# A change to a kernel

A Trainium2 kernel in Tile. Each change is traced through the code before it is run; then its result is given, and at the end why.

## The inputs

From the reference program:

~~~python
D_MODEL = 2048
BATCH = 1
SEQ = 256
DEPTH = 2
HEAD_DIM = 128
ROPE_THETA = 10000.0
BLOCK_Q = 128
EPS = 1e-6
NEG_INF = -1e30
A_HEADS = 8
A_KV_HEADS = 2
IDX_HEADS = 16
IDX_DIM = 128
IDX_TOPK = 256
CONV_CH = 1024
CONV_WIDTH = 31
C_HEADS = 8
N_BRANCH = 3
A_WIDTH = A_HEADS * HEAD_DIM
A_KV_WIDTH = A_KV_HEADS * HEAD_DIM
C_WIDTH = C_HEADS * HEAD_DIM
SPLITS = (A_WIDTH, A_KV_WIDTH, A_KV_WIDTH, A_WIDTH,
          IDX_HEADS * IDX_DIM, IDX_DIM, IDX_HEADS,
          2 * CONV_CH, CONV_CH,
          C_WIDTH, C_WIDTH, C_WIDTH, C_WIDTH,
          N_BRANCH * D_MODEL)
IN_WIDTH = sum(SPLITS)
kernel_name = "hybrid_dsa_conformer_stickbreak_block"
_drawn_inputs = setup_inputs
def setup_inputs(seed: int = 0) -> dict:
    key = jax.random.key(seed)
    ks = jax.random.split(key, 14)
    f32 = jnp.float32
    nrm = lambda k, shape, scale: jax.random.normal(k, shape, f32) * scale
    return {
        "x": nrm(ks[0], (BATCH, SEQ, D_MODEL), 1.0),
        "norm_w": 1.0 + nrm(ks[1], (DEPTH, D_MODEL), 0.02),
        "w_in": nrm(ks[2], (DEPTH, D_MODEL, IN_WIDTH), D_MODEL ** -0.5),
        "conv_w": nrm(ks[3], (DEPTH, CONV_WIDTH, 1, CONV_CH), CONV_WIDTH ** -0.5),
        "conv_b": nrm(ks[4], (DEPTH, CONV_CH), 0.01),
        "conv_ln_w": 1.0 + nrm(ks[5], (DEPTH, CONV_CH), 0.02),
        "conv_ln_b": nrm(ks[6], (DEPTH, CONV_CH), 0.01),
        "w_a_out": nrm(ks[7], (DEPTH, A_WIDTH, D_MODEL), A_WIDTH ** -0.5),
        "w_b_out": nrm(ks[8], (DEPTH, CONV_CH, D_MODEL), CONV_CH ** -0.5),
        "w_c_out": nrm(ks[9], (DEPTH, C_WIDTH, D_MODEL), C_WIDTH ** -0.5),
        "w_out": nrm(ks[10], (DEPTH, D_MODEL, D_MODEL), (2.0 * D_MODEL) ** -0.5),
        "final_norm_w": 1.0 + nrm(ks[11], (D_MODEL,), 0.02),
    }
def setup_inputs(seed=0):
    import zlib
    import numpy as np
    out = dict(_drawn_inputs(seed))
    spreads = {}
    factors = {'norm_w': 4.499, 'conv_b': 8.0, 'conv_ln_w': 8.0, 'conv_ln_b': 8.0, 'final_norm_w': 2.91}
    for name, (base, spread) in spreads.items():
        noise = np.random.default_rng([zlib.crc32(name.encode()), seed]).standard_normal(out[name].shape)
        drawn = base * np.exp(spread * noise) if base else spread * noise
        out[name] = __import__('jax').numpy.asarray(drawn.astype(out[name].dtype))
    for name, factor in factors.items():
        out[name] = (out[name] * factor).astype(out[name].dtype)
    return out
~~~

## The kernel

This version passes the check below. Parts that the changes do not touch are left out, as marked.

~~~python
from contextlib import ExitStack, contextmanager, nullcontext
from functools import partial
import concourse.bass as bass
import concourse.tile as tile
from concourse import mybir
from concourse._compat import with_exitstack
F32 = mybir.dt.float32
F32R = mybir.dt.float32r
AF = mybir.ActivationFunctionType
ALU = mybir.AluOpType
AX = mybir.AxisListType
P = 128
S = 256
NT = S // P
D = 2048
KD = D // P
CW = 1024
KC = CW // P
DEPTH = 2
NH = 8
NIH = 16
# ... lines 22 to 27 stand in the diff
EPS = 1e-6
NEG = -1e30
TAKEN = -3e38
SCALE = float(128 ** -0.5)
WI_SCALE = float(16 ** -0.5 * 128 ** -0.5)
O_QA, O_KA, O_VA, O_ZA = 0, 1024, 1280, 1536
O_QI, O_KI, O_WI = 2560, 4608, 4736
O_UA, O_UG, O_ZB = 4752, 5776, 6800
O_QC, O_KC, O_VC, O_ZC, O_G = 7824, 8848, 9872, 10896, 11920
# ... lines 37 to 41 left out
def trunk(ctx: ExitStack, tc: tile.TileContext, x, w_in, xt, w_a, w_b, w_c, w_out,
# ... lines 43 to 45 left out
    wp = ctx.enter_context(tc.tile_pool(name="weights", bufs=1))
    sp = ctx.enter_context(tc.tile_pool(name="slots", bufs=1))
    tp = ctx.enter_context(tc.tile_pool(name="temps", bufs=1))
    dp = ctx.enter_context(tc.tile_pool(name="scratch", bufs=1, space=bass.MemoryType.DRAM))
    ap = ctx.enter_context(tc.tile_pool(name="acc", bufs=2, space=bass.MemoryType.PSUM))
    mp = ctx.enter_context(tc.tile_pool(name="mm", bufs=2, space=bass.MemoryType.PSUM))
# ... lines 52 to 59 stand in the diff
    eps = cp.tile([P, 1], F32, name="eps")
    nc.vector.memset(eps, EPS)
    ident = cst[:, C_ID:C_ID + P]
    upper = cst[:, C_UP:C_UP + P]
# ... lines 64 to 68 left out
    cos1, sin1 = cst[:, C_COS:C_COS + S], cst[:, C_SIN:C_SIN + S]
    cos2, sin2 = heads(cos1, 2), heads(sin1, 2)
    uid = [0]
    def nm(s):
# ... lines 73 to 79 stand in the diff
        return b[k // KC][:, k % KC, :]
    def parts(n):
        return [slot(F32R).rearrange("p (k w) t -> p k w t", w=2) for _ in range(n // 4)]
    class Lazy(list):
        def __init__(self, n, make):
            super().__init__([None] * n)
            self.make = make
        def __getitem__(self, i):
            if super().__getitem__(i) is None:
                self[i] = self.make()
            return super().__getitem__(i)
    def part(b, i, k, n=1, ts=slice(0, S)):
        return b[k // 4][:, k % 4:k % 4 + n, i, ts]
    def hi(b, k, n=1, ts=slice(0, S)):
        return part(b, 0, k, n, ts)
    def lo(b, k, n=1, ts=slice(0, S)):
        return part(b, 1, k, n, ts)
    def split_at(b, k, n, src, ts=slice(0, S)):
        split(hi(b, k, n, ts), lo(b, k, n, ts), src)
    def mm_tile():
        return mp.tile([P, 1024], F32, tag="mm", name=nm("mm"))
    def acc_tile():
        return ap.tile([P, 512], F32, tag="acc", bufs=4, name=nm("acc"))
    def t4():
        return tp.tile([P, 1024], F32, tag="t4", bufs=4, name=nm("t4"))
    def ev():
        return tp.tile([P, 512], F32, tag="ev", bufs=3, name=nm("ev"))
    def small(w=16, bufs=8):
        return tp.tile([P, w], F32, tag=f"sm{w}", bufs=bufs, name=nm("sm"))
    waiting = []
    count = [0]
    stages = []
    def advance(e):
        try:
            e[1] = count[0] + next(e[0])
        except StopIteration:
            stages.remove(e)
# ... lines 117 to 123 stand in the diff
            try:
                e[0] = count[0] + next(e[1])
            except StopIteration:
                pending.remove(e)
    def settle():
        while pending:
            step_on(pending[0])
    def background(mm):
        while pending and pending[0][0] <= count[0]:
# ... lines 133 to 139 stand in the diff
        stages.append([gen, 0])
    def finish():
        while stages:
            advance(stages[0])
    hold = [False]
    def drain(after):
# ... lines 146 to 159 stand in the diff
    newest = [None]
# ... lines 161 to 167 stand in the diff
        with tc.high_priority():
            o = 0
            for c0, c in segs:
                src = w[k0 * P:(k0 + kn) * P, c0:c0 + c].rearrange("(k p) c -> p k c", p=P)
                if count[0] == 1:
# ... lines 173 to 184 left out
    def high(u):
        with tc.high_priority():
            newest_parts[0] = nc.scalar.copy(u[1], u[0])
    def low(u):
        with tc.high_priority():
            newest_parts[1] = sub = nc.vector.tensor_sub(u[2], u[0], u[1].bitcast(F32))
        drain(sub)
# ... lines 192 to 196 left out
    def mult(o, lhsT, rhs, start, stop):
        newest[0] = nc.tensor.matmul(o, lhsT, rhs, start=start, stop=stop, skip_group_check=True)
        return newest[0]
    def chunk_T(w, c0, n, act, nk):
        nf = n // P
        acc = [acc_tile() for _ in range(nf)]
        ku = min(8, 1024 // n)
        for k0 in range(0, nk, ku):
# ... lines 205 to 231 left out
    def turned(srcs, use, later=LATER, tmp=None):
        n = len(srcs)
        if tmp is None:
            tmp = tp.tile([P, n * 512], F32, tag="zt", bufs=1, name=nm("zt"))
        c = srcs[0].shape[1]
        z = away([v.rearrange("p (k e) -> p k e", e=P) for v in srcs], tmp[:, :n * c])
        def rest():
            y = tp.tile([P, n * 512], F32, tag="zy", bufs=1, name=nm("zy"))
            y = y[:, :n * c].rearrange("p (u k i) -> p u k i", u=n * 4, i=32)
            back(z, y)
            yield later - 2
            yield from use(y)
        pending.append([count[0] + 2, rest()])
    def by_feature(y):
        return y.rearrange("p u k i -> p k u i")
    def blocks(v):
        return v.rearrange("p k (u i) -> p k u i", i=32)
    def chunk_F(w, c0, act, nk, use, later=LATER):
        turned(chunk_N(w, [(c0, 512)], act, nk), use, later)
# ... lines 251 to 261 left out
    def chunk_first(act, units, accs=None, ks=(0, KD)):
        acc = accs or token_accs()
        for k0 in range(*ks, 2):
# ... lines 265 to 277 left out
    def token_products(accs, n, w_, act, k0, ku, nk, ts):
        for i, j in ((0, 0), (1, 0), (0, 1)):
            for t, acc in zip(ts, accs):
                for k in range(ku):
                    a = part(act, i, k0 + k, 1, slice(t * P, (t + 1) * P))[:, 0, :]
                    mm = mult(acc[:, :n], a, w_[j][:, k, :], k0 + k == 0 and i == 0 and j == 0,
                              k0 + k == nk - 1 and j == 1)
        return mm
    def token_accs():
        return [acc_tile() for _ in range(NT)]
    def wide_accs():
        mm = mm_tile()
        return [mm[:, t * 512:(t + 1) * 512] for t in range(NT)]
    def chunk_N(w, segs, act, nk, ku=2, accs=None, ks=None):
        n = sum(c for _, c in segs)
        if accs is None:
            accs = token_accs()
# ... lines 295 to 350 stand in the diff
            buf = small(8)[:, :4 * w_]
        m, r, a, b = (buf[:, i * w_:(i + 1) * w_] for i in range(4))
        with tc.high_priority(offset=URGENT):
            nc.scalar.activation(r, ssum, AF.Sqrt, scale=1.0 / n, bias=eps)
            nc.vector.tensor_scalar(m, ssum, 1.0 / n, EPS, op0=ALU.mult, op1=ALU.add)
            nc.vector.reciprocal(r, r)
            nc.vector.tensor_mul(a, r, r)
            nc.vector.scalar_tensor_tensor(b, m, -0.5, a, op0=ALU.mult, op1=ALU.mult)
            nc.vector.scalar_tensor_tensor(r, b, 1.5, r, op0=ALU.add, op1=ALU.mult)
        return r
# ... lines 361 to 365 left out
        with tc.high_priority(offset=URGENT):
# ... lines 367 to 371 left out
    def split(h, l, src):
        nc.scalar.copy(h, src)
        nc.vector.tensor_sub(l, src, h.bitcast(F32))
    def pair(n):
        return tuple(tp.tile([P, n], F32R, tag=t, bufs=1, name=nm(t)) for t in ("ph", "pl"))
# ... lines 377 to 387 left out
    def rope(acc, *dsts):
# ... lines 389 to 391 left out
        with tc.high_priority():
# ... lines 393 to 398 left out
            for dst in dsts:
                two = isinstance(dst, tuple)
                e = o + (dst[0] if two else dst).shape[2]
                if two:
                    nc.vector.tensor_add(a3[:, :, o:e], a3[:, :, o:e], s3[:, :, o:e])
                    split(*dst, a3[:, :, o:e])
                else:
                    nc.vector.tensor_add(dst, a3[:, :, o:e], s3[:, :, o:e])
                o = e
    def sigmoid_of(y):
# ... lines 409 to 425 stand in the diff
        if q == 0:
            nc.vector.tensor_scalar(o, yT[:, c, 0:S], wq, pr[:, P_CB + c:P_CB + c + 1], op0=ALU.mult, op1=ALU.add)
        else:
            nc.vector.scalar_tensor_tensor(o, yT[:, c, q:q + S], wq, o, op0=ALU.mult, op1=ALU.add)
    def x_squares(xc, ssq, q, ts, offset=URGENT):
        n = xc[0].shape[-1]
        sq = ev()
        with tc.high_priority(offset=offset):
# ... lines 434 to 443 left out
        with tc.high_priority(offset=URGENT):
# ... lines 445 to 447 left out
    def next_x():
        return Lazy(KD // KC, slot), Lazy(KD // 4, lambda: parts(4)[0])
    xn = next_x()
    def load_x(k, n=2):
        with tc.high_priority(offset=URGENT), queued():
            first[0] = nc.sync.dma_start(xn[0][k // KC][:, k % KC:k % KC + n, :], xt[:, C_ID + k * S:C_ID + (k + n) * S].rearrange("p (k t) -> p k t", t=S))
    with tc.high_priority(offset=URGENT), queued():
        first[0] = nc.sync.dma_start(x0n, xt[:, :C_ID + S])
    load_x(1, 1)
    ssq = None
    for layer in range(DEPTH):
# ... lines 459 to 463 left out
        hx = parts(KD)
# ... lines 465 to 467 left out
        with tc.manual_schedule(engines={nc.vector.engine}), ExitStack() as order:
            def scale_x(i):
# ... lines 470 to 473 left out
                else:
                    for j in range(2):
                        nc.vector.scalar_tensor_tensor(xs[:, j, :], x_at(k + j), nw[:, k + j:k + j + 1], rb,
                                                       op0=ALU.mult, op1=ALU.mult)
                nc.scalar.copy(hi(hx, k, 2), xs)
            def low_x(i):
                k = i * 2
                xs = xT[k // KC][:, k % KC:k % KC + 2, :]
# ... lines 482 to 488 stand in the diff
            sgs = [ev() for _ in range(2)]
            def follow(k0):
                u = k0 // 2 - (layer == 0)
# ... lines 492 to 508 left out
            def load(n=1):
                for _ in range(n):
                    if todo:
                        loaded.append(load_unit(w, *todo.pop(0)))
            def convert(n=1):
                for _ in range(n):
                    if loaded:
                        u = loaded.pop(0)
                        high(u)
                        low(u)
                        ready.append(u)
# ... lines 520 to 611 left out
            def early(k0):
# ... lines 613 to 616 left out
            def start_1(k0):
                if k0 == 6:
                    state["r"] = rsqrt_mean(ssq_total(ssq), D)
                    state["dg"] = diag_cols(state["r"])
                return advance_units(k0)
# ... lines 622 to 629 stand in the diff
                    if units is follow:
                        order.close()
                    chunk_first(ux, units, both[c], r_)
            else:
                order.close()
                ga, ua = both = token_accs(), token_accs()
# ... lines 636 to 642 left out
        yT = sp.tile([P, KC, S + PAD], F32, tag="yT", bufs=1, name=nm("yT"))
        nc.vector.memset(yT[:, :, 0:PAD], 0.0)
        cv = slot()
        def taps(j, yT=yT, cv=cv, pr=pr):
# ... lines 647 to 651 left out
            while ops:
                n = 1 + (len(waiting) % 3 > 0)
                waiting.append([4, ops[:n]])
                ops = ops[n:]
        def use_u(j, y, yT=yT):
# ... lines 657 to 675 left out
        ks = slot(F32R)
# ... lines 677 to 780 left out
        def index(qi=qi, ki=ki, wi=wi, bias=bias, indexed=indexed):
# ... lines 782 to 812 left out
        qcT = slot()
        def use_q(h, y, qcT=qcT):
# ... lines 815 to 819 left out
        def attend(t, cs, qaT=qaT, roped=roped, kaT=kaT, qk=qk, va=va, bias=bias, attended=attended):
# ... lines 821 to 823 left out
            while True:
                wait = roped.get(cs[-1] * 4, count[0]) + (3 if t else 12) - count[0]
# ... lines 826 to 887 left out
        ga = parts(KC)
# ... lines 889 to 901 left out
        stuck = []
        def stick(h0, stuck=stuck, qcT=qcT, kcT=kcT, vcr=vcr, diag=diag):
# ... lines 904 to 915 left out
            for h in range(4):
                nc.tensor.matmul(pss[h // 2][:, 512 + h % 2 * P:512 + (h % 2 + 1) * P], kcT[:, h0 + h, P:S],
                                 qcT[:, h0 + h, P:S], start=True, stop=True)
            pairs = []
# ... lines 920 to 926 stand in the diff
                nc.vector.scalar_tensor_tensor(lb[:, :768], ps[:, :768], 0.0, nk[:, :768],
                                               op0=ALU.min, op1=ALU.subtract)
                nc.vector.scalar_tensor_tensor(nk[:, :768], ps[:, :768], 0.0, nk[:, :768],
                                               op0=ALU.max, op1=ALU.add)
# ... lines 931 to 973 left out
            stuck.extend([h0 // 4] * NT)
            yield 1
        def sticks(stick=stick):
            for h0 in range(0, NH, 4):
# ... lines 978 to 984 stand in the diff
        def summed_parts(ps, vs):
# ... lines 986 to 1081 stand in the diff
            if layer == 0:
                nc.sync.dma_start(xc, xin[:, :, c0:c0 + n])
            else:
                nc.sync.dma_start(xc, x1[:, :, c0:c0 + n].rearrange("t p d -> p t d"))
            return xc
        def emit_x(xc, accs, q, c0, ts):
            n = xc.shape[-1]
            with tc.high_priority(offset=URGENT):
                for a_, t in zip(accs, ts):
                    nc.vector.tensor_add(xc[:, t, :], a_, xc[:, t, :])
            if last:
                sq = ev()
# ... lines 1094 to 1100 stand in the diff
                       t4() if q == 1 else None)
        def store_x(xc, c0):
# ... lines 1103 to 1145 stand in the diff
        with tc.high_priority(offset=URGENT):
            nc.vector.reduce_sum(known, ssq[:, :, :3], axis=AX.X)
            nc.vector.tensor_scalar(half, known, -0.5 / D, -0.5 * EPS, op0=ALU.mult, op1=ALU.add)
# ... lines 1149 to 1155 stand in the diff
            unit(w_out[layer], KC + k0, 2, [(c0, n)], dst=(oh[k0 // 4][:, ks, :], ol[k0 // 4][:, ks, :]))
        for t in range(NT):
            m, r, b = (small(1) for _ in range(3))
            kn, hf, ss = known[:, t:t + 1], half[:, t:t + 1], ssq[:, t, 3:4]
# ... lines 1160 to 1163 left out
            else:
                token_products([accs[t]], n, (oh[0], ol[0]), mx, KC, 4, KD, [t])
                token_products([accs[t]], n, (oh[1], ol[1]), mx, KC + 4, 2, KD - 2, [t])
                with tc.high_priority(offset=URGENT):
# ... lines 1168 to 1174 stand in the diff
                            mult(pt[:, :256], part(mx, i, KD - 2 + k, 1, slice(t * P, (t + 1) * P))[:, 0, :],
                                 v[1][:, 2 + k, js], q == 0 and k == 0, q == 2 and k == 1)
                    with tc.high_priority(offset=URGENT):
# ... lines 1178 to 1188 stand in the diff
                nc.vector.reciprocal(r, r)
                nc.vector.tensor_scalar(b, r, r, m, op0=ALU.mult, op1=ALU.mult)
                nc.vector.scalar_tensor_tensor(r, b, 1.5, r, op0=ALU.add, op1=ALU.mult)
                for j0, j1, eng in ((0, 256, nc.sync), (1536, D, nc.scalar), (256, 896, nc.sync), (896, 1536, nc.sync)):
                    js = slice(j0, j1)
# ... lines 1194 to 1215 left out
def kernel(x, norm_w, w_in, conv_w, conv_b, conv_ln_w, conv_ln_b, w_a_out, w_b_out, w_c_out, w_out,
# ... lines 1217 to 1225 left out
    ins = {
        "x": np.asarray(x).reshape(S, D), "w_in": w_in,
        "xt": np.concatenate([col(norm_w, KD).reshape(P, -1),
# ... lines 1229 to 1235 stand in the diff
        arrays[f"in_{name}_dram"] = a
        args.append(nc.dram_tensor(f"in_{name}_dram", a.shape, mybir.dt.from_np(a.dtype), kind="ExternalInput").ap())
    args.append(nc.dram_tensor("out_0_dram", (S, D), F32, kind="ExternalOutput").ap())
# ... lines 1239 to 1242 left out
~~~

## The check

Each version is built for the chip and then run in the instruction-level simulator with its race detector on. The run must end, and the outputs must be finite and agree with the reference within bounds. A version can fail by a data race, a semaphore race, a deadlock, NaN or inf, wrong values, a read of memory that it has not written, or a refusal by the build. The simulator fills memory that was never written with NaN and refuses most reads of bytes that still belong to an earlier tile. Tile gives a tile its slot at its first write; tiles of one tag take their slots in the order in which the code first writes them, while other ready work may be reordered; a deadlock over slots is found when the kernel is built.

## Change 1, to the kernel above

~~~diff
--- before.py
+++ after.py
@@ -22,6 +22,9 @@
 TOPK = 64
 TAPS = 31
 PRE = 2
+RAWS = 5
+PARTS = 2
+LOADS = 4
 LATER = 10
 URGENT = 10 ** 6
 PAD = TAPS - 1
@@ -52,8 +55,11 @@
     cst = cp.tile([P, C_END], F32, name="cst")
     xin = x.rearrange("(t p) d -> p t d", p=P)
     first = [None]
+    fixed = [False]
+    def issue_after(ins):
+        return nullcontext() if fixed[0] else tc.issue_after(ins)
     def queued():
-        return tc.issue_after(first[0].ins) if first[0] is not None else nullcontext()
+        return issue_after(first[0].ins) if first[0] is not None else nullcontext()
     x0n = cp.tile([P, C_ID + S], F32, name="x0n")
     idle = tp.tile([P, P], F32, tag="dg", bufs=1, name="idle")
     nc.vector.memset(idle, 0.0)
@@ -73,7 +79,7 @@
         uid[0] += 1
         return f"{s}_{uid[0]}"
     def slot(dt=F32):
-        return sp.tile([P, KC, S], dt, tag="s8", bufs=12, name=nm("s8"))
+        return sp.tile([P, KC, S], dt, tag="s8", bufs=13, name=nm("s8"))
     def big():
         return [slot(), slot()]
     def at(b, k):
@@ -117,7 +123,7 @@
     pending = []
     @contextmanager
     def behind():
-        with tc.high_priority(), tc.issue_after(newest_parts[0].ins), tc.issue_after(newest_parts[1].ins):
+        with tc.high_priority(), issue_after(newest_parts[0].ins), issue_after(newest_parts[1].ins):
             yield
     def step_on(e):
         with behind():
@@ -133,7 +139,7 @@
             step_on(pending[0])
         for e in stages[:2]:
             if e[1] <= count[0]:
-                with tc.issue_after(mm.ins):
+                with issue_after(mm.ins):
                     advance(e)
                 break
     def start(gen):
@@ -146,14 +152,14 @@
         if hold[0]:
             return
         while waiting and waiting[0][0] <= 0:
-            with tc.issue_after(after.ins):
+            with issue_after(after.ins):
                 for f in waiting.pop(0)[1]:
                     f()
             break
         for it in waiting:
             it[0] -= 1
     def flush():
-        with tc.issue_after(newest_parts[1].ins):
+        with issue_after(newest_parts[1].ins):
             while waiting:
                 for f in waiting.pop(0)[1]:
                     f()
@@ -161,7 +167,7 @@
     newest_parts = [None, None]
     def load_unit(w, k0, kn, segs, dst=None):
         n = sum(c for _, c in segs)
-        raw = wp.tile([P, kn, n], F32, tag="raw", bufs=4, name=nm("raw"))
+        raw = wp.tile([P, kn, n], F32, tag="raw", bufs=RAWS, name=nm("raw"))
         if dst is None:
             dst = (wp.tile([P, kn, n], F32R, tag=t, bufs=3, name=nm(t)) for t in ("wh", "wl"))
         count[0] += 1
@@ -295,56 +301,159 @@
         for k0 in range(*(ks or (0, nk)), ku):
             background(token_products(accs, n, unit(w, k0, ku, segs), act, k0, ku, nk, range(NT)))
         return accs
-    def seven(w, c0, act, sums, banks):
-        X, Y, Z, W = banks
-        raw = {}
-        keep = slot().rearrange("p (k a) t -> p k (a t)", a=2)
-        V, R5, U1, U2 = (keep[:, i, :] for i in range(4))
-        def fetch(*names):
-            for b in names:
-                k, n = ((0, 0), (0, 1), (1, 0), (1, 1))[("B11", "B12", "B21", "B22").index(b)]
-                raw[b] = slot().rearrange("p (k a) t -> p k (a t)", a=2)
-                src = w[k * 512:(k + 1) * 512, c0 + n * 512:c0 + (n + 1) * 512].rearrange("(k p) c -> p k c", p=P)
-                with tc.high_priority():
-                    nc.sync.dma_start(raw[b], src)
-        def minus(dst, a, b):
-            with tc.high_priority():
-                nc.vector.tensor_sub(raw[dst], raw[a], raw[b])
-        def product(b, a, k0, t, bank, start):
-            ts = slice(t * P, (t + 1) * P)
+    def pieces(n):
+        v = tp.tile([P, 512], F32R, tag="ev", bufs=3, name=nm("ev"))
+        return v[:, :n], v[:, 256:256 + n]
+    class Step:
+        def __init__(self, load, mm, cost=1.0, late=False):
+            self.load, self.mm, self.cost, self.late = load, mm, cost, late
+            self.raw = self.parts = None
+            self.events = []
+        def at(self, offset, f, early=False):
+            self.events.append((offset, early, f))
+            return self
+    def source(w, k0, kn, c0, n=512):
+        return w[k0 * P:(k0 + kn) * P, c0:c0 + n].rearrange("(k p) c -> p k c", p=P)
+    def raw_unit(w, k0, c0):
+        raw = wp.tile([P, 2, 512], F32, tag="raw", bufs=RAWS, name=nm("raw"))
+        nc.sync.dma_start(raw, source(w, k0, 2, c0))
+        return raw
+    def plain(w, k0, c0, act, banks, start, stop, nk=2):
+        st = Step(lambda: raw_unit(w, k0, c0), None)
+        def mm(w_):
+            for i, j in ((0, 0), (1, 0), (0, 1)):
+                for t, bank in enumerate(banks()):
+                    for k in range(2):
+                        a = part(act, i, k0 + k, 1, slice(t * P, (t + 1) * P))[:, 0, :]
+                        m = mult(bank, a, w_[j][:, k, :], start and i + j + k == 0, stop and j == 1 and k == 1)
+            return m
+        st.mm = mm
+        return st
+    def once(make):
+        kept = []
+        def get():
+            if not kept:
+                kept.append(make())
+            return kept[0]
+        return get
+    def chunk_steps(w, c0, act, nk, done, banks=None, ks=None, delay=1):
+        banks = once(banks or token_accs)
+        ks = ks or range(0, nk, 2)
+        steps = [plain(w, k0, c0, act, banks, k0 == ks[0], k0 == ks[-1]) for k0 in ks]
+        steps[-1].at(delay, lambda: done(banks()))
+        return steps
+    class Seven:
+        def __init__(self, w, c0, act, sums, added=()):
+            self.banks = banks = {}
+            self.steps = {}
+            def bank(n):
+                if n not in banks:
+                    banks[n] = acc_tile()
+                return banks[n]
+            self.bank = bank
+            def block(k, n, h):
+                return source(w, k * 4 + h * 2, 2, c0 + n * 512)
+            twos = {}
+            def two(h):
+                g = "pl" if h else "ph"
+                twos[h] = tp.tile([P, 1024], F32, tag=g, bufs=1, name=nm(g)).rearrange("p (k c) -> p k c", k=2)
+                nc.sync.dma_start(twos[h], block(0, 1, h))
+            def more(h, k, n):
+                nc.gpsimd.dma_start(twos[h], block(k, n, h), accum_op=ALU.add)
+            fourth = {}
+            def four(h):
+                fourth[h] = raw_unit(w, 4 + h * 2, c0 + 512)
+            def plus(h):
+                nc.vector.tensor_add(twos[h], twos[h], fourth[h])
+            third = {}
+            def three(h):
+                third[h] = wp.tile([P, 2, 512], F32, tag="raw", bufs=RAWS, name=nm("raw"))
+                nc.sync.dma_start(third[h], block(0, 1, h))
+            def and_more(h):
+                nc.gpsimd.dma_start(third[h], block(1, 1, h), accum_op=ALU.add)
+            def product(name, a, k0, t, to, start, load, late=False):
+                for h in range(2):
+                    def mm(w_, h=h):
+                        for i, j in ((0, 0), (1, 0), (0, 1)):
+                            for k in range(2):
+                                m = mult(bank(to), part(a, i, k0 + h * 2 + k, 1, slice(t * P, (t + 1) * P))[:, 0, :],
+                                         w_[j][:, k, :], start and h + i + j + k == 0, False)
+                        return m
+                    self.steps[name, h] = Step(partial(load, h), mm, 0.5, late)
+            def unit_of(k, n):
+                return lambda h: raw_unit(w, k * 4 + h * 2, c0 + n * 512)
+            product("M1", act, 0, 0, "X", True, unit_of(0, 0))
+            product("M5", sums, 4, 1, "W", True, lambda h: twos[h], True)
+            product("M6", sums, 0, 0, "Y", False, lambda h: twos[h], True)
+            product("M2", act, 4, 0, "X", False, unit_of(1, 0))
+            product("M7", sums, 0, 1, "Y", False, lambda h: third[h], True)
+            product("M3", sums, 4, 0, "Z", False, unit_of(1, 1))
+            product("M4", act, 4, 1, "Y", False, lambda h: twos[h], True)
             for h in range(2):
-                u = (raw[b][:, h * 2:h * 2 + 2, :],
-                     *(wp.tile([P, 2, 512], F32R, tag=g, bufs=3, name=nm(g)) for g in ("wh", "wl")))
-                count[0] += 0.5
-                high(u)
-                low(u)
-                for i, j in ((0, 0), (1, 0), (0, 1)):
-                    for k in range(2):
-                        mm = mult(bank, part(a, i, k0 + h * 2 + k, 1, ts)[:, 0, :], u[1 + j][:, k, :],
-                                  start and h + i + j + k == 0, False)
-                background(mm)
-                yield
-        def steps():
-            yield from product("B11", act, 0, 0, X, True)
-            with tc.high_priority():
-                nc.scalar.copy(V, X)
-                minus("B12", "B12", "B11")
-            yield from product("B12", sums, 4, 1, Z, True)
-            with tc.high_priority():
-                nc.vector.tensor_add(R5, Z, V)
-            minus("B12", "B22", "B12")
-            yield from product("B12", sums, 0, 0, Y, True)
-            with tc.high_priority():
-                nc.vector.tensor_add(U1, Y, V)
-            yield from product("B21", act, 4, 0, X, False)
-            minus("B11", "B12", "B11")
-            yield from product("B11", sums, 0, 1, Y, False)
-            with tc.high_priority():
-                nc.vector.tensor_add(U2, Y, V)
-            minus("B21", "B21", "B12")
-            yield from product("B21", act, 4, 1, W, True)
-            yield from product("B22", sums, 4, 0, Z, False)
-        return fetch, steps(), {(0, 1): U2, (1, 0): U1, (1, 1): R5}
+                st = self.steps
+                st["M5", h].at(-PARTS - 8, partial(two, h), True)
+                st["M5", h].at(-PARTS - 5, partial(more, h, 0, 0), True)
+                if "M6" in added:
+                    st["M6", h].at(-PARTS - 5, partial(four, h), True)
+                    st["M6", h].at(-PARTS, partial(plus, h), True)
+                else:
+                    st["M5", h].at(-PARTS + 1, partial(more, h, 1, 1), True)
+                st["M6", h].at(-PARTS + 1, partial(more, h, 1, 0), True)
+                st["M7", h].at(-PARTS - 7, partial(three, h), True)
+                st["M7", h].at(-PARTS - 4, partial(and_more, h), True)
+            st["M1", 1].at(1, lambda: nc.scalar.copy(bank("Y"), bank("X")))
+            held = once(ev)
+            st["M5", 1].at(1, lambda: nc.scalar.copy(held(), bank("W")))
+            st["M6", 1].at(1, lambda: nc.vector.tensor_sub(bank("Z"), held(), bank("Y")))
+            st["M7", 1].at(1, lambda: nc.vector.tensor_sub(bank("W"), held(), bank("Y")))
+        def __getitem__(self, key):
+            return self.steps[key]
+    def gather(spec, **named):
+        lists = {n: list(v) for n, v in named.items() if isinstance(v, list)}
+        out = []
+        for word in spec.split():
+            n, _, many = word.partition("*")
+            if n in lists:
+                for _ in range(int(many or 1)):
+                    out.append(lists[n].pop(0))
+            else:
+                g, p = n.split(".")
+                out += [named[g][p, h] for h in range(2)] if len(p) == 2 else [named[g][p[:2], "ab".index(p[2])]]
+        assert not any(lists.values()), {n: len(v) for n, v in lists.items()}
+        return out
+    def run(steps, extra=()):
+        n = len(steps)
+        events = {}
+        for i, st in enumerate(steps):
+            for off, early, f in st.events:
+                events.setdefault((max(i + off, -PARTS), early), []).append(f)
+        steps = [*steps, *extra]
+        got = 0
+        for s in range(-PARTS, n):
+            for f in events.pop((s, True), ()):
+                f()
+            while got < len(steps) and got <= s + PARTS + LOADS:
+                if not steps[got].late:
+                    steps[got].raw = steps[got].load()
+                got += 1
+            if s + PARTS < len(steps):
+                st = steps[s + PARTS]
+                if st.raw is None:
+                    st.raw = st.load()
+                st.parts = (st.raw, *(wp.tile([P, 2, 512], F32R, tag=t, bufs=3, name=nm(t)) for t in ("wh", "wl")))
+                high(st.parts)
+                low(st.parts)
+            if s < 0:
+                continue
+            count[0] += steps[s].cost
+            mm = steps[s].mm(steps[s].parts[1:])
+            for f in events.pop((s, False), ()):
+                f()
+            background(mm)
+        for key in sorted(events):
+            for f in events[key]:
+                f()
+        return [st.parts for st in steps[n:]]
     def rsqrt_mean(ssum, n, buf=None):
         w_ = ssum.shape[-1]
         if buf is None:
@@ -409,17 +518,18 @@
         sg = t4().rearrange("p (u k i) -> p u k i", k=4, i=32)
         nc.scalar.activation(sg, y, AF.Sigmoid)
         return sg
+    def gate_use(k, o, b, done, y):
+        sg = sigmoid_of(y)
+        yield 1
+        while (done() if done is not None else False):
+            advance(stages[0])
+        nc.vector.tensor_mul(y, y, sg)
+        nc.vector.tensor_mul(y, y, blocks(o[:, k:k + 4, :]).rearrange("p k u i -> p u k i"))
+        split(blocks(hi(b, k, 4)), blocks(lo(b, k, 4)), by_feature(y))
     def gate(c0, o, b, w, hx, done=None):
-        def use(k, y):
-            sg = sigmoid_of(y)
-            yield 1
-            while done is not None and done.count(k // 4) < NT:
-                advance(stages[0])
-            nc.vector.tensor_mul(y, y, sg)
-            nc.vector.tensor_mul(y, y, blocks(o[:, k:k + 4, :]).rearrange("p k u i -> p u k i"))
-            split(blocks(hi(b, k, 4)), blocks(lo(b, k, 4)), by_feature(y))
         for k in range(0, KC, 4):
-            chunk_F(w, c0 + k * P, hx, KD, partial(use, k), LATER + 2 if k else LATER - 1)
+            chunk_F(w, c0 + k * P, hx, KD, partial(gate_use, k, o, b, (lambda k=k: done.count(k // 4) < NT) if done is not None else None),
+                    LATER + 2 if k else LATER - 1)
     def tap(yT, cv, pr, c, q):
         wq = pr[:, P_CW + c * TAPS + q:P_CW + c * TAPS + q + 1]
         o = cv[:, c, :]
@@ -482,7 +592,7 @@
                 nc.vector.tensor_sub(lo(hx, k, 2), xs, hi(hx, k, 2).bitcast(F32))
             def spread(dg):
                 rps = mm_tile()
-                with tc.high_priority(offset=URGENT), tc.issue_after(newest[0].ins):
+                with tc.high_priority(offset=URGENT), issue_after(newest[0].ins):
                     for i, v in enumerate(dg):
                         nc.tensor.matmul(rps[:, :S], ones_r, v, start=i == 0, stop=i == 1)
                 nc.scalar.copy(rb, rps[:, :S])
@@ -622,8 +732,8 @@
             if layer == 0:
                 order.enter_context(tc.manual_schedule(engines={nc.scalar.engine, nc.tensor.engine}))
             else:
-                load(PRE)
-                convert(PRE)
+                ready += early_parts
+                del todo[:PRE]
             if layer == 0:
                 ga, ua = both = token_accs(), token_accs()
                 for units, (c, *r_) in zip((start_0, early, start_0, follow), runs):
@@ -920,7 +1030,7 @@
             for ps in pss:
                 nk, lb = t4(), t4()
                 ab = nc.scalar.activation(nk[:, :768], ps[:, :768], AF.Abs)
-                with tc.issue_after(ab.ins):
+                with issue_after(ab.ins):
                     nc.scalar.preload_act_table_set("natural_log_exp_and_others")
                 nc.scalar.activation(nk[:, :768], nk[:, :768], AF.Exp, scale=-1.0)
                 nc.scalar.activation(nk[:, :768], nk[:, :768], AF.Ln, bias=1.0)
@@ -978,7 +1088,7 @@
                 yield from stick(h0)
         start(sticks())
         def mean_parts(v):
-            h, l = pair(S)
+            h, l = pieces(S)
             nc.scalar.activation(h, v, AF.Copy, scale=1.0 / CW)
             nc.vector.scalar_tensor_tensor(l, v, 1.0 / CW, h.bitcast(F32), op0=ALU.mult, op1=ALU.subtract)
             return h, l
@@ -986,96 +1096,90 @@
             for i, v in enumerate(vs):
                 nc.tensor.matmul(ps, ones_r, v, start=i == 0, stop=i == 1)
         def conv_norm(cv=cv, pr=pr):
-            work = t4()
-            red = [work[:, i * S:(i + 1) * S] for i in range(4)]
+            yT = sp.tile([P, KC, S + PAD], F32, tag="yT", bufs=1, name=nm("yT")).rearrange("p k t -> p (k t)")
+            red = [yT[:, i * S:(i + 1) * S] for i in range(4)]
             sums = red[2:]
             for i in range(2):
                 nc.vector.tensor_reduce(red[i], cv[:, i * 4:i * 4 + 4, :].rearrange("p c t -> p t c"), op=ALU.add, axis=AX.X)
+                yield 1
             nc.vector.tensor_add(red[0], red[0], red[1])
             vs = mean_parts(red[0])
             yield 3
             ps = mm_tile()
             summed_parts(ps[:, :S], vs)
+            yield 1
             for i in range(2):
                 cs = cv[:, i * 4:i * 4 + 4, :]
                 nc.vector.tensor_sub(cs, cs, heads(ps[:, :S], 4))
                 sq = t4()
                 nc.scalar.activation(sq.rearrange("p (c t) -> p c t", c=4), cs, AF.Square)
+                yield 1
                 nc.vector.tensor_reduce(sums[i], sq.rearrange("p (c t) -> p t c", c=4), op=ALU.add, axis=AX.X)
+                yield 1
             nc.vector.tensor_add(sums[0], sums[0], sums[1])
             vs = mean_parts(sums[0])
-            yield 6
+            yield 4
             ps = mm_tile()
             summed_parts(ps[:, :S], vs)
-            r = rsqrt_mean(ps[:, :S], 1, t4())
+            yield 1
+            r = rsqrt_mean(ps[:, :S], 1, yT[:, 4 * S:8 * S])
+            yield 1
             for i in range(2):
                 cs = cv[:, i * 4:i * 4 + 4, :]
                 nc.vector.tensor_mul(cs, cs, heads(r, 4))
+                yield 1
                 sg = t4()
                 for c in range(4):
                     cc = i * 4 + c
                     lw, lb = pr[:, P_LW + cc:P_LW + cc + 1], pr[:, P_LB + cc:P_LB + cc + 1]
                     nc.scalar.activation(sg[:, c * S:(c + 1) * S], cs[:, c, :], AF.Sigmoid, bias=lb, scale=lw)
                     nc.vector.tensor_scalar(cs[:, c, :], cs[:, c, :], lw, lb, op0=ALU.mult, op1=ALU.add)
+                yield 1
                 nc.vector.tensor_mul(cs, cs, sg.rearrange("p (c t) -> p c t", c=4))
-        mg = [v.rearrange("p a b -> p (a b)").rearrange("p (j t d) -> p j t d", j=2, t=NT) for v in big()]
+                yield 1
+        mgs = Lazy(2, lambda: slot().rearrange("p a b -> p (a b)").rearrange("p (j t d) -> p j t d", j=2, t=NT))
+        def mg(j, t, mgs=mgs):
+            return mgs[j // 2][:, j % 2, t, :]
         mx = Lazy(KD // 4, lambda: parts(4)[0])
         mf = Lazy(1, slot)
-        def use_m(j, y):
+        def use_m(j, y, mx=mx, mf=mf):
             split(blocks(hi(mx, j * 4, 4)), blocks(lo(mx, j * 4, 4)), by_feature(y))
             if j < 2:
                 nc.scalar.copy(blocks(mf[0][:, j * 4:j * 4 + 4, :]), by_feature(y))
-            if j == 1:
-                yield 1
-                (a11, a12), (a21, a22) = ([mf[0][:, i * 4:i * 4 + 4, t * P:(t + 1) * P] for i in range(2)] for t in range(NT))
-                nc.vector.tensor_add(a22, a21, a22)
-                nc.vector.tensor_sub(a21, a11, a21)
-                nc.vector.tensor_sub(a11, a22, a11)
-                nc.vector.tensor_sub(a12, a12, a11)
             yield 0
-        for b in (0, 2, 1):
-            gx = ga if b == 0 else gc if b == 2 else gb
-            for j in range(4):
-                if b == 0 and j == 3:
-                    gc = parts(KC)
-                    gate(O_ZC, qcT, gc, w, hx, stuck)
-                if b == 2 and j == 2:
-                    flush()
-                    start(conv_norm())
-                if b == 2 and j == 3:
-                    finish()
-                    gb = parts(KC)
-                    gate(O_ZB, cv, gb, w, hx)
-                g = chunk_N(w, [(O_G + b * D + j * 512, 512)], hx, KD)
-                sg = [ev() for _ in range(NT)]
-                with tc.high_priority():
-                    for t in range(NT):
-                        nc.scalar.activation(sg[t], g[t], AF.Sigmoid)
-                if j == 0:
-                    settle()
-                y = chunk_N((w_a, w_b, w_c)[b][layer], [(j * 512, 512)], gx, KC)
-                with tc.high_priority():
-                    for t in range(NT):
-                        dst = mg[j // 2][:, j % 2, t, :]
-                        if b == 0:
-                            nc.vector.tensor_mul(dst, y[t], sg[t])
-                        else:
-                            nc.vector.tensor_mul(sg[t], y[t], sg[t])
-                            nc.vector.tensor_add(dst, dst, sg[t])
-                if b == 1:
-                    turned([mg[j // 2][:, j % 2, t, :] for t in range(NT)], partial(use_m, j), LATER - 1)
+        def gated(g, sg):
+            for t in range(NT):
+                nc.scalar.activation(sg[t], g[t], AF.Sigmoid)
+        def merge(b, j, y, sg):
+            for t in range(NT):
+                dst = mg(j, t)
+                if b == 0:
+                    nc.vector.tensor_mul(dst, y[t], sg[t])
+                else:
+                    nc.vector.tensor_mul(sg[t], y[t], sg[t])
+                    nc.vector.tensor_add(dst, dst, sg[t])
+        for j in range(4):
+            if j == 2:
+                gc = parts(KC)
+                gate(O_ZC, qcT, gc, w, hx, stuck)
+            g = chunk_N(w, [(O_G + j * 512, 512)], hx, KD)
+            sg = [ev() for _ in range(NT)]
+            with tc.high_priority():
+                gated(g, sg)
+            if j == 0:
+                settle()
+            y = chunk_N(w_a[layer], [(j * 512, 512)], ga, KC)
+            with tc.high_priority():
+                merge(0, j, y, sg)
         last = layer == DEPTH - 1
         warm_sqrt()
         if last:
             ssq = small(8).rearrange("p (t j) -> p t j", t=NT)
-            xf = [slot(), slot()]
-            xfr = [v.rearrange("p a b -> p (a b)") for v in xf]
-            fw = slot()
-            fwr = fw.rearrange("p a b -> p (a b)")
-            nc.sync.dma_start(fwr, fnw.partition_broadcast(P))
+            xfr = Lazy(NT, lambda: slot().rearrange("p a b -> p (a b)"))
+            fwl = Lazy(1, lambda: slot().rearrange("p a b -> p (a b)"))
         else:
             ssq = small(8).rearrange("p (t j) -> p t j", t=NT)
-            xn = (big(), parts(KD))
+            xn = next_x()
         nwn = cst[:, C_NW + (DEPTH - 1) * KD:C_NW + DEPTH * KD]
         def residual(c0, n):
             xc = t4()[:, :NT * n].rearrange("p (t d) -> p t d", t=NT)
@@ -1094,7 +1198,7 @@
                 for t in ts:
                     with tc.high_priority(offset=URGENT):
                         nc.scalar.activation(sq[:, :n], xc[:, t, :], AF.Square, accum_out=ssq[:, t, q:q + 1])
-                    nc.vector.tensor_mul(xfr[t][:, c0:c0 + n], xc[:, t, :], fwr[:, c0:c0 + n])
+                    nc.vector.tensor_mul(xfr[t][:, c0:c0 + n], xc[:, t, :], fwl[0][:, c0:c0 + n])
             else:
                 x_squares([xc[:, t, :] for t in ts], ssq, q, ts)
                 turned([xc[:, t, :] for t in ts], partial(x_parts_F, xn, c0 // P, nwn), LATER - 2 + (q == 3),
@@ -1103,43 +1207,114 @@
             if not last:
                 n = xc.shape[-1]
                 nc.scalar.dma_start(x1[:, :, c0:c0 + n].rearrange("t p d -> p t d"), xc)
+        def differences(x8, sums, ks):
+            h = len(ks)
+            (a11, a12), (a21, a22) = ([x8[i][:, :, t * P:(t + 1) * P] for i in range(2)] for t in range(NT))
+            nc.vector.tensor_sub(a22, a21, a22)
+            nc.vector.tensor_sub(a21, a11, a21)
+            nc.vector.tensor_sub(a11, a22, a11)
+            nc.vector.tensor_add(a12, a12, a11)
+            for i in range(2):
+                split_at(sums, i * 4 + ks[0], h, x8[i])
         sums = parts(KC)
-        with tc.high_priority():
-            for i in range(0, KC, 4):
-                split_at(sums, i, 4, mf[0][:, i:i + 4, :])
-        wo = w_out[layer]
+        for ks in ((0, 1), (2, 3)):
+            x8 = t4().rearrange("p (k t) -> p k t", t=S)
+            for i in range(2):
+                nc.vector.tensor_add(x8[:, i * 2:i * 2 + 2, :], hi(hx, i * 4 + ks[0], 2).bitcast(F32), lo(hx, i * 4 + ks[0], 2).bitcast(F32))
+            differences([x8[:, i * 2:i * 2 + 2, :] for i in range(2)], sums, ks)
+        gb = Lazy(KC // 4, lambda: parts(4)[0])
+        wc, wb, wo = w_c[layer], w_b[layer], w_out[layer]
+        held = {}
+        def keep_gate(b, j, g):
+            sg = held[b, j] = t4().rearrange("p (t d) -> p t d", t=NT)
+            gated(g, [sg[:, t, :] for t in range(NT)])
+        def merged(b, j, y):
+            sg = held.pop((b, j))
+            merge(b, j, y, [sg[:, t, :] for t in range(NT)])
+            if b == 1:
+                turned([mg(j, t) for t in range(NT)], partial(use_m, j), LATER - 1)
+        kept_x, acc3 = {}, once(lambda: [mm_tile()[:, :512] for _ in range(NT)])
+        def output(q, banks, k0):
+            if last and q == 3:
+                return [plain(wo, k, q * 512, mx, acc3, k == 0, False) for k in range(0, KC, 2)]
+            def finished():
+                xc = kept_x.pop(q)
+                emit_x(xc, banks(), q, q * 512, list(range(NT)))
+                store_x(xc, q * 512)
+            def ask():
+                kept_x[q] = residual(q * 512, 512)
+            banks = once(banks or wide_accs)
+            steps = [plain(wo, k, q * 512, mx, banks, k == 0, k == KD - 2) for k in range(k0, KD, 2)]
+            steps[-1].at(1, finished).at(-4, ask)
+            return steps
+        def gates(b, j, added=()):
+            c0 = O_G + b * D + j * 512
+            g = Seven(w, c0, hx, sums, added)
+            rest = [[plain(w, k0, c0 + i * 512, hx, lambda i=i: [g.bank(v) for v in ("XY", "ZW")[i]], False, k0 == KD - 2)
+                     for k0 in range(KC, KD, 2)] for i in range(2)]
+            for i in range(2):
+                rest[i][-1].at(1, lambda i=i: keep_gate(b, j + i, [g.bank(v) for v in ("XY", "ZW")[i]]))
+            return g, rest[0], rest[1]
+        def products(b, wy, j, gx):
+            return chunk_steps(wy, j * 512, gx, KC, partial(merged, b, j), wide_accs)
+        def gate_steps(c0, o, b, done):
+            out = []
+            for k in range(0, KC, 4):
+                def use(y, k=k):
+                    return gate_use(k, o, b, done, y)
+                out += chunk_steps(w, c0 + k * P, hx, KD, lambda a, use=use, k=k: turned(a, use, LATER + 2 if k else LATER - 1))
+            return out
+        def norm():
+            flush()
+            start(conv_norm())
         p0 = 0 if last else 2
-        X, W, Z, Y = (acc_tile() for _ in range(4))
-        banks = X, Y, Z, W
-        fetch, subs, extra = seven(wo, p0 * 512, mx, sums, banks)
-        fetch("B11", "B12")
-        later_blocks = [("B22",), ("B21",)]
-        acc = {p0: [X, W], p0 + 1: [Z, Y], 2 - p0: wide_accs(), 3 - p0: wide_accs()}
-        done = [0]
-        def stretch(q, k0, k1):
-            for k in range(k0, k1, 2):
-                chunk_N(wo, [(q * 512, 512)], mx, KD, accs=acc[q], ks=(k, k + 2))
-                done[0] += 1
-                if done[0] % 2 and later_blocks:
-                    fetch(*later_blocks.pop(0))
-                if done[0] >= (1 if last else 2):
-                    next(subs, None)
-        def finished(q):
-            c0 = q * 512
-            xc = residual(c0, 512)
-            with tc.high_priority():
-                for t in range(NT):
-                    if (q - p0, t) in extra:
-                        nc.vector.tensor_add(xc[:, t, :], xc[:, t, :], extra[q - p0, t])
-            emit_x(xc, acc[q], q, c0, list(range(NT)))
-            store_x(xc, c0)
+        osums = Lazy(2, lambda: parts(4)[0])
+        def output_sums():
+            x8 = mf[0]
+            for ks in ((0, 1), (2, 3)):
+                differences([x8[:, i * 4 + ks[0]:i * 4 + ks[0] + 2, :] for i in range(2)], osums, ks)
+        g2, c2, d2 = gates(2, 0, ("M6",))
+        h2, e2, f2 = gates(2, 2)
+        g1, c1, d1 = gates(1, 0)
+        h1, e1, f1 = gates(1, 2)
+        y2, y1 = ([products(b, wy, j, gx) for j in range(4)] for b, wy, gx in ((2, wc, gc), (1, wb, gb)))
+        zb = gate_steps(O_ZB, cv, gb, lambda: bool(stages))
+        zb[0].at(-24, norm)
+        y1[3][0].at(0, output_sums)
+        if last:
+            y1[3][1].at(0, lambda: nc.sync.dma_start(fwl[0], fnw.partition_broadcast(P)))
+        o = Seven(wo, p0 * 512, mx, osums)
+        qs = {}
+        for q in range(4):
+            own = q in (p0, p0 + 1)
+            banks = (lambda v: lambda: [o.bank(n) for n in v])("ZW" if q - p0 else "XY") if own else None
+            qs[q] = output(q, banks, KC if own else 0)
+        rest = "g.M7 g.M3a g.M3b d g.M4a d g.M4b d*2 c*4"
+        woven = "g.M1a y g.M1b y g.M5a y g.M5b y g.M6a y g.M6b y g.M2a y g.M2b y " + rest
+        steps = gather("g.M1 g.M5 g.M6 g.M2 " + rest, g=g2, c=c2, d=d2)
+        steps += gather(woven, g=h2, y=y2[0] + y2[1], c=e2, d=f2)
+        steps += zb
+        steps += gather(woven, g=g1, y=y2[2] + y2[3], c=c1, d=d1)
+        steps += gather(woven, g=h1, y=y1[0] + y1[1], c=e1, d=f1)
+        steps += y1[2] + y1[3]
         c, d = 2 - p0, 3 - p0
-        stretch(c, 0, KD - 4)
-        stretch(d, 0, KC if last else KD - 4)
-        for q in (c, p0, p0 + 1) if last else (c, d, p0, p0 + 1):
-            stretch(q, KC if q in (p0, p0 + 1) else KD - 4, KD)
-            finished(q)
-        assert next(subs, None) is None
+        if last:
+            steps += qs[c][:6] + gather(
+                "g.M1 g.M5 g.M2 c*2 g.M6 d*4 g.M7 g.M3a g.M3b f g.M4a f g.M4b f*2 e*4",
+                g=o, c=qs[c][6:], d=qs[d], e=qs[p0], f=qs[p0 + 1])
+        else:
+            steps += qs[c][:4] + qs[d][:4] + gather(
+                "g.M1a c g.M1b c g.M5a d g.M5b d g.M6a c g.M6b c g.M2a d g.M2b d g.M7 g.M3a g.M3b f g.M4a f g.M4b f*2 e*4",
+                g=o, c=qs[c][4:], d=qs[d][4:], e=qs[p0], f=qs[p0 + 1])
+        extra = []
+        if not last:
+            extra = [plain(w_in[layer + 1], k0, O_UG, None, None, False, False) for k0 in range(0, 2 * PRE, 2)]
+        order = ExitStack()
+        order.enter_context(tc.manual_schedule(engines={e.engine for e in (nc.vector, nc.scalar, nc.tensor, nc.sync, nc.gpsimd)}))
+        fixed[0] = True
+        early_parts = run(steps, extra)
+        fixed[0] = False
+        order.close()
         if not last:
             continue
         known, half = small(2), small(2)
@@ -1149,7 +1324,7 @@
             nc.vector.tensor_scalar(known, known, 1.0 / D, EPS, op0=ALU.mult, op1=ALU.add)
         c0, n = 1536, 512
         xc = residual(c0, n)
-        accs = acc[3]
+        accs = acc3()
         oh, ol = ([slot(F32R).rearrange("p (k a) t -> p k (a t)", a=2) for _ in range(2)] for _ in range(2))
         for k0 in range(0, KC, 2):
             ks = slice(k0 % 4, k0 % 4 + 2)
@@ -1168,7 +1343,7 @@
                     nc.vector.tensor_add(xc[:, t, :], accs[t], xc[:, t, :])
                 sa, kn, hf = (small(1) for _ in range(3))
                 sq = ev()
-                for j, (pt, s_) in enumerate(((acc_tile(), sa), (mm_tile(), ss))):
+                for j, (pt, s_) in enumerate(((acc_tile(), sa), (acc_tile(), ss))):
                     js = slice(j * 256, (j + 1) * 256)
                     for q, (i, v) in enumerate(((0, oh), (1, oh), (0, ol))):
                         for k in range(2):
@@ -1178,11 +1353,11 @@
                         nc.vector.tensor_add(xc[:, t, js], pt[:, :256], xc[:, t, js])
                         nc.scalar.activation(sq[:, js], xc[:, t, js], AF.Square, accum_out=s_)
                         if j == 0:
-                            nc.vector.tensor_mul(xfr[t][:, c0:c0 + 256], xc[:, t, js], fwr[:, c0:c0 + 256])
+                            nc.vector.tensor_mul(xfr[t][:, c0:c0 + 256], xc[:, t, js], fwl[0][:, c0:c0 + 256])
                 with tc.high_priority(offset=URGENT):
                     nc.vector.tensor_scalar(kn, sa, 1.0 / D, known[:, t:t + 1], op0=ALU.mult, op1=ALU.add)
                     nc.vector.tensor_scalar(hf, sa, -0.5 / D, half[:, t:t + 1], op0=ALU.mult, op1=ALU.add)
-                    nc.vector.tensor_mul(xfr[t][:, c0 + 256:D], xc[:, t, js], fwr[:, c0 + 256:D])
+                    nc.vector.tensor_mul(xfr[t][:, c0 + 256:D], xc[:, t, js], fwl[0][:, c0 + 256:D])
             with tc.high_priority(offset=URGENT):
                 nc.scalar.activation(r, ss, AF.Sqrt, scale=1.0 / D, bias=kn)
                 nc.vector.tensor_scalar(m, ss, -0.5 / D, hf, op0=ALU.mult, op1=ALU.add)
@@ -1229,7 +1404,8 @@
                               np.asarray(x).reshape(S, KD, P).transpose(2, 1, 0).reshape(P, -1)], axis=1), "w_a": w_a_out, "w_b": w_b_out, "w_c": w_c_out,
         "w_out": w_out, "fnw": final_norm_w, "consts": _constants(col(norm_w, KD), params),
     }
-    nc = _bacc.Bacc("TRN2", target_bir_lowering=False, num_devices=1)
+    nc = _bacc.Bacc("TRN2", target_bir_lowering=False, num_devices=1,
+                     dynamic_dma_scratch_size=4096)
     arrays, args = {}, []
     for name, a in ins.items():
         a = np.ascontiguousarray(a)
~~~

### Trace

1. Diff order.
   - Constants: `RAWS = 5`, `PARTS = 2`, `LOADS = 4`.
   - `issue_after` becomes a null context while `fixed[0]` is set.
   - Tag `s8` goes from 12 to 13 buffers, `raw` from 4 to 5.
   - `seven` becomes `Step`, `plain`, `chunk_steps`, `Seven`, `gather`, `run`.
   - `gate_use` is lifted out of `gate`, and `done` becomes a callable.
   - Layer 1 takes `early_parts` as its first two converted units.
   - `mean_parts` uses tag `ev`; `conv_norm` uses tag `yT` and yields more often.
   - `mg`, `gb`, `xfr`, `fwl` become lazy; `osums` is new and lazy.
   - The tail of the layer becomes one list of steps, run with five engines in program order.
   - The last pair of banks uses `acc_tile` twice, and the DMA scratch is cut to 4096.

2. Space. `s8` is 8·256·4 = 8 KiB, so one more buffer adds 8 KiB; `raw` at `[P, 2, 512]` adds 4 KiB. The scratch argument falls to 4096, against the 16 KiB per-partition carveout that the Trainium skill's SBUF page gives for DMA descriptors, so space is given back if the argument counts bytes per partition. The whole total cannot be formed from the printed lines.

3. PSUM. `acc` has 4 one-bank tiles and `mm` has 2 two-bank tiles: eight banks. A `Seven` takes X, W, Y, Z, all four `acc` tiles, and `wide_accs` takes one `mm` tile. While h2 runs, the `mm` users are y2[0] (steps 1 to 7), then y2[1] (steps 9 to 15), and one `ps` of `conv_norm`: two at once. This fits.

4. Can Y and Z, seeded by an engine, accumulate? `nc.scalar.copy(bank("Y"), bank("X"))` is followed by M6 with `start=False`. The Trainium skill's PSUM page says engine writes leave the `has_written` bits alone and that a matmul without the first flag adds only where the bit is set. The last users of the four `acc` banks before g2 are 512-wide chunks: `O_G`, `O_ZC` and the `w_a` products through `token_accs`, each writing every column. The bits are therefore set. X and W open with `start=True` over all 512 columns. `tensor_sub(bank("Z"), held(), bank("Y"))` has one PSUM input, `held` being in SBUF. Closed.

5. Can `raw` starve under a fixed order? Take g2: M1 is steps 0, 1; M5 2, 3; M6 4, 5; M2 6, 7; M7 8, 9. At s = -2, `four` takes two buffers and M1 two. At s = -1, `three(0)` takes the fifth. At s = 0, `three(1)` and M2a reuse the M1 buffers, converted at -2 and -1. At s = 1 M2b waits for `plus(0)`, emitted at s = 2 on the vector engine. `plus(0)` needs `twos[0]`, the accumulating DMA and `fourth[0]`, all issued earlier on their queues. No cycle follows.

6. `s8` before the output phase: hx 4, sums 2, mg 2, cv 1, gc 2, gb 2 make 13. `mx[0]`, `mf`, `mx[1]` then need gc (dead after y2[3]) and cv (dead after the gate). osums needs two more after hx and sums die with h1. At the end mx 4, osums 2, xfr 2, fwl 1, oh and ol 4 make 13 even if osums still lives. No shortage shows.

7. Who writes gb before y1[0]? The last zb chunk hands over at +1, then 2, then `LATER + 2 - 2 = 10`, then 1: about 14 counts. g1 lies between, with 16 + 14·0.5 = 23 counts. Closed by that margin.

8. The same question for `mx`: is each quarter written before its first read? The writer is `use_m(j)`, called through `turned(..., partial(use_m, j), LATER - 1)` from `merged`. Quarter 3 (k = 12 to 15) comes from y1[3], the last entry before the output steps. Let C be the count after y1[3]'s last step.
   - `steps[-1].at(delay, ...)` with delay 1 fires at the next step, at count C+1, after that step's matmuls.
   - `pending.append([count[0] + 2, rest()])` sets C+3.
   - At C+3 `step_on` runs `back`, and `yield later - 2` with later = 9 gives 7: next due C+10.
   - Only that second resume reaches `use_m(3)` and its `split` into `mx[3]`.

9. Layer 0 reads. `qs[c][:4] + qs[d][:4]` read k = 0 to 7, counts C+1 to C+8. Then M1a 8.5, c (k = 8) 9.5, M1b 10, where `background` writes `mx[3]`. The next c (k = 10) is at 11; k = 12 comes after M6a. In order.

10. Layer 1 (`last`, p0 = 0, c = 2). `qs[c]` has eight steps, k = 0, 2, ..., 14. `qs[c][:6]` takes k = 0 to 10 at C+1 to C+6. Then `"g.M1 g.M5 g.M2 c*2 ..."`: `gather` appends both halves of each product, cost 0.5 each. M1: 6.5, 7. M5: 7.5, 8. M2: 8.5, 9. The first of `c*2`, k = 12, has count C+10.

11. Within that step `run` does `count[0] += steps[s].cost`, then `mm = steps[s].mm(...)`, and only afterwards `background(mm)`. So the matmuls with `part(act, i, 12 + k, ...)` are emitted before `pending` is looked at; M2b at C+9 was too early for C+10. `part` indexes `b[3]`, and `Lazy.__getitem__` makes the tile on the spot, with no writer yet.

12. Does any other line write `mx[3]` sooner? `settle()` is called in the first loop at `j == 0` and earlier, not in `run`. `finish`, `flush` and `drain` do not touch `pending`. Earlier pending entries could only delay it, since `background` looks at `pending[0]`. `count` moves only by `cost` in `run`; `load_unit` is not called there. Nothing else does. The order is fixed by program text, so no schedule puts the split first.

13. Remaining places, briefly. `output_sums` at y1[3][0] reads `mf`, written by `use_m(0)` and `use_m(1)`, whose chunks end 18 and more steps earlier. `fwl[0]` is loaded at y1[3][1], before `emit_x`. `early_parts` are loaded by `run` as extra steps. These close.

14. Weighing. Slots, banks and seeded accumulation close on the printed lines. The fault of steps 8 to 12 is certain on every schedule: in the last layer the k = 12 matmuls of output quarter 2 read a quarter of `mx` whose first write is emitted one `background` call later. The forecast is a read of memory that nothing has written; a builder that rejects a tile read before its first write would turn the same fault into a build failure.

Verdict before the run: it reads memory that it has not written, or goes out of bounds (chance of passing: 12 in 100).

### Result

The version read memory that it had not written, or went out of bounds.

~~~text
RuntimeError: Attempt to read data for sbuf tensor s8_3010_16367 (id: 2724) accessed memory that's potentially conflicting with
  - s8_2511_13835 (line 82, id: 2262)
~~~

## Trying a fix

The read of s8_3010_16367 (id 2724) met bytes of s8_2511_13835 (id 2262, made at line 82, in slot). Steps 8 to 12 find late writes of mx, but an earlier quarter fails first, and `background` looks only at `pending[0]`. Quarter 2's turn is queued at C-3, turned back at C-1 and written at C+6; layer 1 reads it for k = 8 at C+5, so s8_3010 is likely mx[2]. Quarter 3 waits behind it, is turned back at C+6 and written at C+13, after k = 12 at C+10. The new order of output steps set this off. Both writes must precede those reads. Shortening the delay keeps the step order, in which quarter 2 must free its `mm` bank before `acc3` takes both.

~~~diff
--- before.py
+++ after.py
@@ -1233,5 +1233,5 @@
             merge(b, j, y, [sg[:, t, :] for t in range(NT)])
             if b == 1:
-                turned([mg(j, t) for t in range(NT)], partial(use_m, j), LATER - 1)
+                turned([mg(j, t) for t in range(NT)], partial(use_m, j), LATER - 4)
         kept_x, acc3 = {}, once(lambda: [mm_tile()[:, :512] for _ in range(NT)])
         def output(q, banks, k0):
~~~

With `LATER - 4` the second wait is 4 counts: mx[2] is written at C+3, before k = 8 at C+5. Quarter 3 is turned back at C+3 and written at C+7, before k = 12 at C+10. Layer 0 only gains margin. No tile or bank is added, and the earlier writes find gc and cv dead, then hx and sums. A left-out line or a second fault in the last layer remains the risk. Chance of passing: 80 in 100.

The patched version passed the check.

The run confirms that writing `mx` earlier closes the fault, not which tile the message named (the patched version was not run on a chip). The patch cures it, giving up three counts of slack between `back` and `use_m`; reordering the steps was another place. "The new order of output steps set this off" is incomplete: `stretch(c, 0, KD - 4)` already read k = 8 early. For quarter 2, `y1[2] + y1[3]` without a gate chunk between is new.

## Why change 1 failed

The deciding rule is in the code: `run` emits a step's matmuls before `background`, and `background` resumes only the head of `pending`. A lazy quarter of `mx` is sound only if the resume that writes it falls in an earlier step than its first read.

Before the change, the eight units of an `O_G` chunk stood between two products of branch 1, so quarter 2 was handed over some twelve counts ahead of quarter 3. In the last layer `stretch(d, 0, KC)` also stood between k = 10 and k = 12 of the first output quarter. The change cut the first distance to four counts and put the six half-cost steps of M1, M5 and M2, three counts in all, in the place of `stretch(d, 0, KC)`.

A chip would be harmed, since the matmuls would multiply another tile's leftover bytes.

The trace in hindsight. Steps 8 to 12 decided it: right mechanism and lines, but the first bad read was missed.

- Step 8, "At C+3 `step_on` runs `back`": false. Quarter 2 heads `pending` until C+6, so quarter 3 resumes at C+6 and is due at C+13, not C+10. Step 11 repeats the wrong C+10 for the write, though its order of read before write holds.
- Step 9, "M1b 10, where `background` writes `mx[3]`": false. The write comes at M5b, C+13; k = 12 at C+15.5 is still safe.
- Step 12 saw that earlier entries "could only delay it" but did not count them, so k = 8 at C+5 against C+6 was missed.
- Step 14, "one `background` call later": false. k = 12 is read at C+10 and written at C+13.

The failing result came after the build, which supports the slot and bank closures; the patched version, which shares those lines, supports the seeding closure too in the simulator.

To carry over. When deferred writers sit in a queue that examines only its head, let no entry resume before the entry ahead of it has left, count its later due times from the resume that it really gets, and compare the write with the first read of every tile so written, not only the last one.
